# A change to a kernel

A Trainium2 kernel in raw Bass. Each change is traced through the code before it is run; then its result is given, and at the end why.

## The inputs

From the reference program:

~~~python
D_MODEL = 2048
BATCH = 1
SEQ = 512
DEPTH = 2
DEC_BATCH = 8
DEC_SEQ = 1
PAST_LEN = 2048
PAGE_SIZE = 128
N_EVEN = (DEPTH + 1) // 2
N_ODD = DEPTH // 2
BRANCH = D_MODEL // 2
HA = 4
DVA = BRANCH // HA
DKA = DVA // 2
GLA_RANK = 16
GLA_TAU = 16.0
GLA_CHUNK = 64
HB = 4
DVB = BRANCH // HB
DKB = DVB // 2
RET_CHUNK = 128
ROPE_BASE = 10000.0
HC = 8
DC = BRANCH // HC
SB_BLOCK = 128
SB_OFFSET_NEAR = 4.0
SB_OFFSET_FAR = 10.0
DG = 8
DGC = BRANCH // DG
D_CHUNK = 128
RMS_EPS = 1e-6
EVEN_SIZES = (HA * DKA, HA * DKA, HA * DVA, GLA_RANK, HA * DVA, HB * DKB, HB * DKB, HB * DVB, HB * DVB)
ODD_SIZES = (HC * DC, HC * DC, HC * DC, HC * DC, BRANCH, BRANCH, BRANCH)
W_EVEN = HA * DVA + HB * DVB
W_ODD = HC * DC + BRANCH
kernel_name = 'hybrid_gla_retnet_stickbreak_chunkmlp_step'
~~~

The reference program's inputs, by name, type and shape:

~~~text
x_prompt: float32 [1, 512, 2048]
x_sample: float32 [8, 1, 2048]
state_gla: float32 [1, 8, 4, 128, 256]
state_ret: float32 [1, 8, 4, 128, 256]
cache_k: float32 [1, 160, 128, 8, 128]
cache_v: float32 [1, 160, 128, 8, 128]
page_table: int32 [8, 16]
c_prompt: float32 [1, 2048]
c_sample: float32 [8, 2048]
e_norm_g: float32 [1, 2048]
e_w_ada: float32 [1, 2048, 6144]
e_b_ada: float32 [1, 6144]
e_w_in: float32 [1, 2048, 6160]
e_w_a2: float32 [1, 16, 512]
e_b_a: float32 [1, 512]
e_gla_norm_g: float32 [1, 1024]
e_ret_norm_g: float32 [1, 1024]
e_w_out: float32 [1, 2048, 2048]
o_norm_g: float32 [1, 2048]
o_w_ada: float32 [1, 2048, 6144]
o_b_ada: float32 [1, 6144]
o_w_in: float32 [1, 2048, 7168]
o_q_norm_g: float32 [1, 128]
o_k_norm_g: float32 [1, 128]
o_sb_offset: float32 [1, 8]
o_v_norm_g: float32 [1, 1024]
o_w_s: float32 [1, 8, 128, 128]
o_b_s: float32 [1, 8, 128]
o_w_out: float32 [1, 2048, 2048]
~~~

## The kernel

This version passes the check below. Parts that the changes do not touch are left out, as marked.

~~~python
from contextlib import ExitStack
import numpy as np
import concourse.bass as bass
from concourse import mybir
F32 = mybir.dt.float32
F32R = mybir.dt.float32r
I32 = mybir.dt.int32
ALU = mybir.AluOpType
ACT = mybir.ActivationFunctionType
P = 128
D = 2048
KC = D // P
T = 512
NB = 8
N = T + NB
HALF = N // 2
NT = T // P
HEADS = 4
RANK = 16
CH = 64
NCH = T // CH
NPAGE, PAGE, NPOOL = 16, 128, 160
HC = 8
BR = D // 2
EPS = 1e-6
DH = P
SCALE = float(DH) ** -0.5
GELU = 1.5957691216057308
SB_OFF = {0: 0, 1: 512, 3: 896, 2: 1024}
SB_ALL = 1280
BIG = 3.0e38
E_QA, E_KA, E_VA, E_RA, E_GA = 0, 512, 1024, 2048, 2064
E_QB, E_KB, E_VB, E_GB = 3088, 3600, 4112, 5136
O_Q, O_K, O_V, O_G, O_U, O_VD, O_GD = (BR * n for n in range(7))
T_RA, T_L0, T_OUT0, T_L1A, T_L1B, T_OUT1 = 0, 1, 49, 65, 81, 121
TILE, MOD = "tile", "mod"
ADA_ORDER = [MOD] * 32
L0_ORDER = [MOD, TILE, MOD, MOD, TILE, MOD, TILE] * 2
L0_LOADS = [TILE, MOD, TILE, MOD, MOD, TILE, MOD] * 2
L1A_ORDER = [TILE] * 4
# ... lines 41 to 47 stand in the diff
L0_TO, L1A_TO, L1B_TO = [0, 1, 3, 2, 4, 5], [0, 1, 2, 3], [0, 1, 3, 4, 2]
OUT1_FIRST = [(0, 1), (0, 0), (1, 0), (1, 1)]
TAKE1 = [8, 9, 10, 11, 12, 13, 14, 15, 0, 1, 2, 3, 4, 5, 6, 7]
Q_AT, Q_SUM, V_AT = [4, 8, 13, 17], [5, 10, 14, 19], [22, 26, 31, 35]
L1A_STEPS = 36
KEYS0_AT = [23, 24, 24, 25, 25, 28, 28, 29, 30, 30, 31, 33, 33, 34, 34, 35]
KEYS_AT = [1, 3, 4, 5, 7, 8, 9, 10]
C_BADA, C_NORM, C_MIX, C_VN, C_QN, C_KN = (0, 48), (96, 112), 128, 144, 152, 153
def constants():
    c = {}
    c["ident"] = np.eye(P)
    t = np.arange(P)
    same = (t[:, None] // CH) == (t[None, :] // CH)
    mid = (t // CH) * CH + CH // 2 - 1
    upto = (same & (t[:, None] <= t[None, :])).astype(np.float64)
    to_mid = (same & (t[:, None] <= mid[None, :])).astype(np.float64)
    c["cum_mid"] = (upto - to_mid) / 16.0
    small = np.zeros((P, 6))
    for n in range(2):
        m, last = to_mid[:, n * CH], upto[:, n * CH + CH - 1]
        small[:, n], small[:, 2 + n], small[:, 4 + n] = m, last, last - m
# ... lines 69 to 98 left out
def build(nc, a, o, cst):
    ctx = ExitStack()
    with ctx:
        def sb(name, shape, dt=F32):
            return ctx.enter_context(nc.sbuf_tensor(name, shape, dt))
        sems = {}
        def s(name):
            if name not in sems:
                sems[name] = ctx.enter_context(nc.semaphore(name))
            return sems[name]
# ... lines 109 to 167 left out
        wa2 = region(T)[0:RANK + 1, :]
# ... lines 169 to 181 left out
        later = mod[0].rearrange("p c n -> p (c n)")[:, 128:248]
        pair_a = arena[:, t0_at:t0_at + 2 * N]
        pair_b = arena[:, t0_at + 2 * N:t0_at + 4 * N]
        pair_c = arena[:, t0_at + 3 * N:t0_at + 5 * N]
        g01, g23, g45 = (arena[:, 512 + 2 * N * n:512 + 2 * N * n + 2 * N] for n in range(3))
        OS = region(64).rearrange("p (h b) -> p h b", h=HC)
        GS = region(64).rearrange("p (h b) -> p h b", h=HC)
        zs = [region(128), mod[0].rearrange("p c n -> p (c n)")[:, 248:376]]
        zsa = region(128)
        qcol, qrow = za[:, 0:64], za[0:64, 64:64 + P]
        orow = z[:, 0:256]
        eps = sb("eps", [P, 1])
        vla = carry.rearrange("p n d -> p (n d)")
        sda = S[:, 0, 0:32]
        ptab = sb("ptab", [1, NB * NPAGE], I32)
        yrow = arena[0:NB, base:base + D]
        yo = [arena[:, base + D + 512 * n:base + D + 512 * n + 512] for n in range(2)]
        pt = [ctx.enter_context(nc.psum_tensor(f"pt{n}", [P, 2, 512], F32)) for n in range(2)]
        m012 = ctx.enter_context(nc.psum_tensor("m012", [P, 1536], F32))
        m3 = ctx.enter_context(nc.psum_tensor("m3", [P, 512], F32))
# ... lines 202 to 208 stand in the diff
            loads = [k for k in (L0_LOADS if name == "l0" else order) for _ in range(2)]
            turns_of = {k: [u for u, kind in enumerate(kinds) if kind is k] for k in (TILE, MOD)}
            by_load = [turns_of[k][loads[:n].count(k)] for n, k in enumerate(loads)]
            phases[name] = (len(stream), iters, kinds, by_load)
            stream += loads * iters
            slot_of += SLOTS[name] * iters
        def place(name, i, u):
            first, iters, kinds, by_load = phases[name]
            if u < len(kinds):
                return first + i * len(kinds) + by_load.index(u)
            if i + 1 < iters:
                return place(name, i + 1, u - len(kinds))
            return place(list(phases)[list(phases).index(name) + 1], 0, u - len(kinds))
        def by_turn(i, turns, value):
            if isinstance(i, int):
                return value(i)
            lo_, hi_ = turns
            step = value(lo_ + 1) - value(lo_)
            assert all(value(j) == value(lo_) + (j - lo_) * step for j in range(lo_, hi_)), turns
            return i * step + (value(lo_) - lo_ * step)
# ... lines 229 to 235 left out
        def tile_no(name, i, u):
            return number(name, i, u, TILE)
# ... lines 238 to 255 left out
        class Chain:
# ... lines 257 to 260 left out
            def end(self, iters, per):
                assert self.n == per, (self.name, self.n)
                self.base += iters * per
# ... lines 264 to 274 left out
        def _(sp):
# ... lines 276 to 287 left out
                sp.dma_start(raw[:, sl, :].rearrange("p (c n) -> p c n", c=src.shape[1]), src)\
                    .then_inc(s(f"raw{sl}"), 16)
            def load_tile(name, i, u, hh, w, col, turns=None):
                load(name, i, u, w[:, 8 * hh:8 * hh + 8, bass.ds(col, P)], turns)
            def load_mod(name, i, u, n, w, col, turns=None):
                load(name, i, u, w[:, 2 * n:2 * n + 2, bass.ds(col, 512)], turns)
            def weights(name, i, order, w_tile, tile_cols, mods=(), turns=None):
                seen = {TILE: 0, MOD: 0}
                for u in phases[name][3]:
                    kind = order[u // 2]
                    n = seen[kind]
                    seen[kind] += 1
                    if kind is TILE:
                        load_tile(name, i, u, n % 2, w_tile, tile_cols[n // 2], turns)
                    else:
                        w_mod, col = mods[n // 8]
                        load_mod(name, i, u, n % 8, w_mod, col, turns)
            v = {k: a[k][0].rearrange("(c p) n -> p c n", p=P)
                 for k in ("e_w_ada", "o_w_ada", "e_w_in", "o_w_in", "e_w_out", "o_w_out")}
            def ada_loads(units):
                for n in units:
# ... lines 309 to 315 stand in the diff
            for name, k in (("e_norm_g", 16), ("o_norm_g", 16), ("e_gla_norm_g", 8), ("e_ret_norm_g", 8),
# ... lines 317 to 323 stand in the diff
            for k in CHIP[1:-1]:
                const(cm[k][:, :], cst[k])
                ada_loads(range(n, n + 2))
                n += 2
            ada_loads(range(n, 64))
# ... lines 329 to 336 stand in the diff
            def ret_cols(i):
                b = HEADS
                return [i * 256 + (E_VB - 256 * b), i * 256 + (E_VB + P - 256 * b), i * P + (E_KB - P * b),
                        i * P + (E_QB - P * b), i * 256 + (E_GB - 256 * b), i * 256 + (E_GB + P - 256 * b)]
            def mods(i, gate0):
                b = (v["e_w_ada"], i * 512 + 2 * D) if gate0 else (v["o_w_ada"], i * 512 + (2 * D - 512 * HEADS))
                return (v["o_w_ada"], i * 512), b
            weights("l0", 0, L0_ORDER, v["e_w_in"], gla_cols(0), mods(0, True))
            with sp.Fori(1, HEADS) as i:
                weights("l0", i, L0_ORDER, v["e_w_in"], gla_cols(i), mods(i, True), (1, HEADS))
            with sp.Fori(HEADS, 2 * HEADS) as i:
                weights("l0", i, L0_ORDER, v["e_w_in"], ret_cols(i), mods(i, False), (HEADS, 2 * HEADS))
            for u, (t, hh) in enumerate(OUT_FIRST):
                load("out0", 0, u, v["e_w_out"][:, 8 * hh:8 * hh + 8, P * t:P * t + P], None)
            with sp.Fori(1, 8) as j:
                weights("out0", j, OUT_ORDER, v["e_w_out"], [j * 256, j * 256 + P], turns=(1, 8))
            def l1a_cols(j):
                return [(O_Q if j < 2 else O_VD) + (j % 2) * 512 + P * t for t in range(4)]
            for u in range(8):
                t, hh = OUT_FIRST[u] if u < 4 else (u // 2, u % 2)
                load_tile("l1a", 0, u, hh, v["o_w_in"], l1a_cols(0)[t])
# ... lines 358 to 360 left out
            def l1b_load(i, u):
                col = (O_K, O_V, O_GD, O_U, O_G)[u // 2]
                load_tile("l1b", i, u, u % 2, v["o_w_in"], i * P + col, (1, 8))
            def out1_load(u):
                t, hh = OUT1_FIRST[u]
                load("out1", 0, u, v["o_w_out"][:, 8 * hh:8 * hh + 8, P * t:P * t + P], None)
# ... lines 367 to 399 left out
        def split_ahead(order, ahead):
            us = [u for u in range(2 * len(order)) if order[u // 2] is TILE]
            after = us + [2 * len(order) + x for x in ahead]
            return {u: after[k + 2] for k, u in enumerate(us) if k + 2 < len(after)}
        def goes_on(name, order, u):
            return order[u // 2] is TILE or (name == "l0" and u in (7, 21))
# ... lines 406 to 435 left out
        def _(pe):
# ... lines 437 to 441 left out
            def unit_ready(name, i, u):
                n = tile_no(name, i, u)
                pe.wait_ge(s("split_hi"), n + 1)
                pe.wait_ge(s("split_lo"), n + 1)
                return tile_no(name, i if isinstance(i, int) else 0, u) % 2
            def tile_unit(name, i, u, hh, par, stage, mix=None, turn_=None, part=(0, 8), half=None):
                b = unit_ready(name, i, u)
                turn_ = hh if turn_ is None else turn_
                for k in range(*part):
                    c, at = 8 * hh + k, 8 * turn_ + k
                    if stage is not None:
                        pe.wait_ge(s("act_ready"), 16 * stage + at + 1)
                    hi, lo = w_hi[:, b, P * k:P * k + P], w_lo[:, b, P * k:P * k + P]
                    for w, x in ((hi, act_hi), (hi, act_lo), (lo, act_hi)):
                        for h in range(2):
                            last = mm(pt[par][:, h, 0:HALF], w, x[:, c, HALF * h:HALF * h + HALF],
                                      start=(at == 0 and w is hi and x is act_hi), stop=(at == 15 and w is lo))
                    if k % 2 and k < 7:
                        go_on(mix)
                    if k == 3:
                        go_on(half)
                if part[1] == 8:
                    last.then_inc(s("pe_tile"), 1)
                go_on(mix)
# ... lines 466 to 479 left out
            def walk(name, i, order, tile0=None, par0=None, stage=None, group=None, late0=0, mix=None, fine=(), begin=0):
                if not begin:
                    go_on(mix)
                t, m = begin // 2, 0
                fold = None
                for u in range(begin, 2 * len(order)):
                    kind, hh = order[u // 2], u % 2
                    if kind is TILE:
                        if hh == 0:
                            pe.wait_ge(s("evac"), tile0 + t - 1 + (late0 if t == 0 else 0))
                        tile_unit(name, i, u, hh, (par0 + t) % 2, stage if t == 0 else None,
                                  half=mix if u in fine else None)
                        t += hh
                    else:
                        if m % 8 == 0:
                            pe.wait_ge(s("mod_read"), group + m // 8)
                        mod_unit(name, i, u, 2 * (m % 8), M[3])
                        m += 1
                    if fold is not None:
                        mod_fold(fold, M[3])
                        fold = None
                    if kind is MOD and m % 8 == 0:
                        fold = group + (m // 8 - 1)
                    if goes_on(name, order, u):
                        go_on(mix)
# ... lines 505 to 508 left out
            def columns():
                pe.wait_ge(s("first_in"), 16 * NFIRST)
                tr(M[0][:, 0:96], rowa[0:96, :])
                tr(M[0][:, 96:154], rowb[0:58, :]).then_inc(s("cols_t"), 1)
            def x_chunk(c):
                b = c % 2
                if c == 0:
                    pe.wait_ge(s("x_in"), 80)
                if c >= 2:
                    pe.wait_ge(s("xt_a"), c - 1)
                    pe.wait_ge(s("xt_s"), c - 1)
                for t in range(NT):
                    tr(pt[b][:, 0, P * t:P * t + P], xin[:, t, P * c:P * c + P])
                tr(pt[b][:, 1, 0:8], xin[0:NB, 4, P * c:P * c + P]).then_inc(s("xt"), 1)
            def feature_sum(src, big, small_, done):
                mm(big, ones[:, :], src[:, 0:T])
                mm(small_, ones[:, :], src[:, T:N]).then_inc(s(done), 1)
            def ada0(g):
                for u in range(8):
                    if u == 0 and g >= 2:
                        pe.wait_ge(s("mod_read"), g - 1)
# ... lines 530 to 535 stand in the diff
                        x_chunk(2 * u)
                        x_chunk(2 * u + 1)
                    if g == 4 and u == 3:
                        pe.wait_ge(s("x_sq"), 1)
                        feature_sum(tmp[4], M[0], M[1][:, 0:8], "x_ss")
            pe.wait_ge(s("cond"), 1)
# ... lines 542 to 548 stand in the diff
                pe.wait_ge(s("wa2_in"), 32)
                for t in range(3):
                    last = mm(M[t], ra_rows[:, P * t:P * t + P], wa2)
                last.then_inc(s("la_x"), 1)
                yield
                pe.wait_ge(s("la_copied"), 1)
                mm(M[0], ra_rows[:, 3 * P:4 * P], wa2)
                for h in range(HEADS):
                    last = mm(M[1][:, 8 * h:8 * h + 8], wa2[:, P * h:P * h + P], ra_rows[:, T:N])
                last.then_inc(s("la_x"), 1)
                yield
            def first0(i, gla):
                pe.wait_ge(s("evac"), i * 6 + (T_L0 + 2))
                if isinstance(i, int) and i == 0:
                    pe.wait_ge(s("la_copied"), 2)
                    pe.wait_ge(s("const_in"), 16 * NCONST)
                else:
                    pe.wait_ge(s("mixed"), i * 2)
                for t in range(NT):
                    for d in range(2):
                        tr(M[1 + t // 2][:, 256 * (t % 2) + P * d:256 * (t % 2) + P * d + P],
# ... lines 570 to 641 left out
            def l0(i, mix, fine=()):
                walk("l0", i, L0_ORDER, i * 6 + T_L0, 1, group=i * 2 + 8, mix=mix, fine=fine)
                finish(mix)
            l0(0, passed(decay_gates(), first0(0, True)))
            with pe.Fori(1, HEADS) as i:
                l0(i, passed(rest0(i - 1), first0(i, True)))
            l0(HEADS, passed(rest0(HEADS - 1), first0(HEADS, False)))
            with pe.Fori(HEADS + 1, 2 * HEADS - 1) as i:
                l0(i, passed(rest0(i - 1), first0(i, False)))
            rest = rest0(2 * HEADS - 1)
            l0(2 * HEADS - 1, last_passed(rest0(2 * HEADS - 2), first0(2 * HEADS - 1, False), rest), FINE)
            for u, part in ((0, (0, 4)), (0, (4, 8)), (1, (0, 4)), (1, (4, 8)),
                            (2, (0, 6)), (3, (0, 6)), (2, (6, 8)), (3, (6, 8))):
                t, hh = OUT_FIRST[u]
                if hh == 0 and part[0] == 0:
                    pe.wait_ge(s("evac"), T_OUT0 + t - 1)
                tile_unit("out0", 0, u, hh, (T_OUT0 + t) % 2, 1 if t == 0 else None, part=part)
                if u == 0:
                    go_on(rest)
                if u == 1 and part[0] == 0:
                    finish(rest)
            with pe.Fori(1, 8) as j:
                walk("out0", j, OUT_ORDER, j * 2 + T_OUT0, T_OUT0 % 2)
# ... lines 665 to 681 left out
            for u, part in ((0, (0, 8)), (1, (0, 8)), (2, (0, 6)), (3, (0, 6)), (2, (6, 8)), (3, (6, 8))):
                t, hh = OUT_FIRST[u]
                if hh == 0:
                    pe.wait_ge(s("evac"), T_L1A + t - 1)
                tile_unit("l1a", 0, u, hh, (T_L1A + t) % 2, 2 if t == 0 else None, part=part)
            for _ in range(4):
                go_on(mix)
            for j in range(4):
                walk("l1a", j, L1A_ORDER, j * 4 + T_L1A, T_L1A % 2, mix=mix, begin=0 if j else 4)
# ... lines 691 to 778 left out
            def l1b(i, odd):
                mix = mix1(i)
                walk("l1b", i, L1B_ORDER, i * 5 + T_L1B, (T_L1B + odd) % 2, mix=mix)
# ... lines 782 to 806 left out
            for u, (t, hh) in enumerate(OUT1_FIRST):
                if u % 2 == 0:
                    pe.wait_ge(s("evac"), T_OUT1 + t - 1)
                tile_unit("out1", 0, u, hh, (1 + t) % 2, 3 if t == 0 else None, last_pick() if u == 0 else None, u % 2)
                go_on(mix)
            walk("out1", 1, OUT_ORDER, T_OUT1 + 2, 1, mix=turn(1, False))
            with pe.Fori(2, 8) as j:
                walk("out1", j, OUT_ORDER, j * 2 + T_OUT1, 1, mix=turn(j, False))
            transposed(7, 1)
        @block.scalar
        def _(act):
# ... lines 818 to 820 left out
            def hi(name, i, u):
                sl, loaded = unit(name, i, u)
                n = tile_no(name, i, u)
                act.wait_ge(s(f"raw{sl}"), loaded)
                if not (isinstance(n, int) and n < 2):
                    act.wait_ge(s("pe_tile"), n - 1)
                f(w_hi[:, tile_no(name, i if isinstance(i, int) else 0, u) % 2, :], raw[:, sl, :], ACT.Copy).then_inc(s("split_hi"), 1)
            def walk(name, i, order, mix=None, ahead=(0, 1), fine=(), evac=None, par0=0, begin=0):
                if not begin:
                    go_on(mix)
                split = split_ahead(order, ahead)
                for u in range(begin, 2 * len(order)):
                    if u in fine:
                        go_on(mix)
                    if u in split:
                        hi(name, i, split[u])
                    if evac is not None and u % 2:
                        act.wait_ge(s("pe_tile"), tile_no(name, i, u) + 1)
                        evac(u // 2, pt[(par0 + u // 2) % 2][:, :, 0:HALF]).then_inc(s("evac"), 1)
                    if goes_on(name, order, u):
                        go_on(mix)
# ... lines 842 to 845 left out
            def rstd(dst, big, small_, width):
                f(dst[:, 0:T], big, ACT.Ln, scale=1.0 / width, bias=eps[:, 0:1])
                step(f(dst[:, T:N], small_, ACT.Ln, scale=1.0 / width, bias=eps[:, 0:1]))
                return f(dst, dst, ACT.Exp, scale=-0.5)
            def norm_rstd(k):
                act.wait_ge(s("x_ss"), k + 1)
                rstd(tmp[4], M[0], M[1][:, 0:8], D).then_inc(s("x_rs"), 1)
            def norm(k, part):
                act.wait_ge(s("ns"), 4 * k + part + 1)
                cs = slice(4 * part, 4 * part + 4)
                f(act_hi[:, cs, T:N], hs[:, cs, :], ACT.Copy).then_inc(s("ns_hi"), 1)
                for c in range(4 * part, 4 * part + 4):
                    act.wait_ge(s("n_t"), 16 * k + c + 1)
                    f(act_hi[:, c, 0:T], tmp[c % 4][:, 0:T], ACT.Identity, bias=mod[k][:, c, 0:1])\
                        .then_inc(s("act_hi"), 1)
            def take(c):
                f(act_hi[:, c, :], wide[:, c, :], ACT.Copy).then_inc(s("act_hi"), 1)
            for dst, src in ((crow[0:1, :], a["c_prompt"]), (crow[1:9, :], a["c_sample"]),
                             (cm["ident"][:, :], cst["ident"]), (cm["fold9"][:, :], cst["fold9"])):
                act.dma_start(dst, src).then_inc(s("cond_in"), 16)
            for t in range(NT):
# ... lines 867 to 872 stand in the diff
                act.wait_ge(s("xt"), c + 1)
                f(wide[:, c, 0:T], pt[c % 2][:, 0, :], ACT.Copy).then_inc(s("xt_a"), 1)
            act.wait_ge(s("xt_a"), KC)
            act.wait_ge(s("xt_s"), KC)
            for c in range(KC):
                if c >= 2:
                    act.wait_ge(s("x_acc"), c - 1)
# ... lines 880 to 891 stand in the diff
                yield
                act.wait_ge(s("la_abs"), 1)
                step(f(vla, vla, ACT.Exp, scale=-1.0))
                f(vla, vla, ACT.Ln, bias=1.0)
                step(f(sda, sda, ACT.Exp, scale=-1.0))
                f(sda, sda, ACT.Ln, bias=1.0).then_inc(s("la_l"), 1)
                yield
                act.wait_ge(s("sd"), 1)
                f(sdec, sdec, ACT.Exp, scale=1.0 / 16.0).then_inc(s("sdec"), 1)
                act.wait_ge(s("sdec"), 1)
                act.wait_ge(s("la"), 1)
                yield
            def first0(i, gla):
                if gla:
                    f(lah, la[:, :, bass.ds(i * P, P)], ACT.Copy).then_inc(s("lah"), 1)
                act.wait_ge(s("v_t"), i + 1)
                f(vtok[:, 0:2, :], M[1].rearrange("p (t d) -> p t d", t=2), ACT.Copy)
                f(vtok[:, 2:4, :], M[2].rearrange("p (t d) -> p t d", t=2), ACT.Copy).then_inc(s("vtok"), 1)
                yield
                if gla:
# ... lines 912 to 941 left out
            def l0(i, mix, ahead=(2, 3), fine=()):
                walk("l0", i, L0_ORDER, mix, ahead=ahead, fine=fine)
                finish(mix)
            l0(0, passed(decay_gates(), first0(0, True)))
            step.straight()
            with act.Fori(1, HEADS) as i:
                step.body(i, 1, 3)
                l0(i, passed(rest0(i - 1), first0(i, True)))
            step.end(HEADS - 1, 3)
            l0(HEADS, passed(rest0(HEADS - 1), first0(HEADS, False)))
            step.straight()
            with act.Fori(HEADS + 1, 2 * HEADS - 1) as i:
                step.body(i, HEADS + 1, 3)
                l0(i, passed(rest0(i - 1), first0(i, False)))
            step.end(HEADS - 2, 3)
            rest = rest0(2 * HEADS - 1)
            l0(2 * HEADS - 1, last_passed(rest0(2 * HEADS - 2), first0(2 * HEADS - 1, False), rest), (0, 1), FINE)
            act.wait_ge(s("pe_tile"), tile_no("out0", 0, 0))
# ... lines 960 to 967 left out
            hi("out0", 0, 2)
            for c in range(10, 14):
                take(c)
            hi("out0", 0, 3)
# ... lines 972 to 975 left out
            hi("out0", 0, 4)
            hi("out0", 0, 5)
# ... lines 978 to 990 left out
            def out0(j):
                mix = y_squares(j)
                walk("out0", j, OUT_ORDER, mix)
                finish(mix)
            with act.Fori(1, 8) as j:
                out0(j)
            norm_rstd(1)
            for part in range(4):
                norm(1, part)
                if part in (1, 2):
                    hi("l1a", 0, part + 1)
# ... lines 1002 to 1009 left out
            for t in range(2):
                hi("l1a", 0, 4 + t)
                act.wait_ge(s("pe_tile"), tile_no("l1a", 0, 2 + t) + 1)
                evac_l1a(0)(t, pt[(T_L1A + t) % 2][:, :, 0:HALF]).then_inc(s("evac"), 1)
# ... lines 1014 to 1056 left out
            for j in range(4):
                walk("l1a", j, L1A_ORDER, mix, evac=evac_l1a(j), par0=T_L1A % 2, begin=0 if j else 4)
# ... lines 1059 to 1119 left out
            def l1b(i, odd):
                mix = mix1(i, odd)
                walk("l1b", i, L1B_ORDER, mix,
# ... lines 1123 to 1131 left out
            act.wait_ge(s("pe_tile"), tile_no("out1", 0, 0))
# ... lines 1133 to 1155 left out
            walk("out1", 0, OUT_ORDER, rows_out(0, True))
            walk("out1", 1, OUT_ORDER, rows_out(1, False))
            with act.Fori(2, 7) as j:
                walk("out1", j, OUT_ORDER, rows_out(j, False))
            walk("out1", 7, OUT_ORDER, rows_out(7, False), ahead=())
# ... lines 1161 to 1164 left out
        def _(dve):
            step = Chain(dve, "dve_step")
            tt, ts_, stt, copy = dve.tensor_tensor, dve.tensor_scalar, dve.scalar_tensor_tensor, dve.tensor_copy
            def lo(name, i, u):
                sl = unit(name, i, u)[0]
                n = tile_no(name, i, u)
                dve.wait_ge(s("split_hi"), n + 1)
                if not (isinstance(n, int) and n < 2):
                    dve.wait_ge(s("pe_tile"), n - 1)
                b = tile_no(name, i if isinstance(i, int) else 0, u) % 2
                tt(w_lo[:, b, :], raw[:, sl, :], w_hi[:, b, :].bitcast(F32), ALU.subtract)\
                    .then_inc(s("split_lo"), 1)
            def halves(x):
                return x.rearrange("p (a n) -> p a n", a=2)
            def mod_rows(name, i, u, bank):
                dve.wait_ge(s("pe_mod"), mod_no(name, i, u) + 1)
                copy(mrow[:, :], bank[:, :]).then_inc(s("mod_row"), 1)
# ... lines 1182 to 1186 left out
            def walk(name, i, order, evac=None, par0=0, group=None, mods=(), mix=None, ahead=(0, 1), late=None, fine=(),
                     begin=0):
                late = late or {}
                if not begin:
                    go_on(mix)
                t, m = begin // 2, 0
                fold = None
                def read_out(k, u):
                    dve.wait_ge(s("pe_tile"), tile_no(name, i, u) + 1)
                    evac(k, pt[(par0 + k) % 2][:, :, 0:HALF]).then_inc(s("evac"), 1)
                split = split_ahead(order, ahead)
                for u in range(begin, 2 * len(order)):
                    if u in fine:
                        go_on(mix)
                    for k, (at, last) in late.items():
                        if u == at:
                            read_out(k, last)
                    if u in split and name != "l1b":
                        lo(name, i, split[u])
                    if order[u // 2] is TILE and u % 2 == 1:
                        if t not in late and evac is not None:
                            read_out(t, u)
                        t += 1
                    if u in split and name == "l1b":
                        lo(name, i, split[u])
                    if fold is not None:
                        mod_add(group + fold, *mods[fold], M[3])
                        fold = None
                    if order[u // 2] is MOD:
                        m += 1
                        if m % 8 == 0:
                            mod_rows(name, i, u, M[3])
                            fold = m // 8 - 1
                    if goes_on(name, order, u):
                        go_on(mix)
            def norm(k, part):
                dve.wait_ge(s("mod_read"), 24 if k else 2 * part + 2)
                cs, ss = slice(4 * part, 4 * part + 4), slice(16 + 4 * part, 20 + 4 * part)
                g = cols[:, C_NORM[k] + 4 * part:C_NORM[k] + 4 * part + 4].unsqueeze(2).to_broadcast([P, 4, 9])
                step(stt(mod[k][:, ss, :], mod[k][:, ss, :], 1.0, g, ALU.add, ALU.mult))
                dve.wait_ge(s("x_rs"), k + 1)
                h4 = hs[:, cs, :]
                step(tt(h4, wide[:, cs, T:N], tmp[4][:, T:N].unsqueeze(1).to_broadcast([P, 4, NB]), ALU.mult))
                step(tt(h4, h4, mod[k][:, ss, 1:9], ALU.mult))
                tt(h4, h4, mod[k][:, cs, 1:9], ALU.add).then_inc(s("ns"), 1)
                def scaled(c):
                    if c >= 4:
                        dve.wait_ge(s("act_ready"), 32 * k + c - 3)
                    stt(tmp[c % 4][:, 0:T], wide[:, c, 0:T], mod[k][:, 16 + c, 0:1], tmp[4][:, 0:T],
                        ALU.mult, ALU.mult).then_inc(s("n_t"), 1)
                scaled(4 * part)
                dve.wait_ge(s("ns"), 4 * k + part + 1)
                dve.wait_ge(s("ns_hi"), 4 * k + part + 1)
                tt(act_lo[:, cs, T:N], h4, act_hi[:, cs, T:N].bitcast(F32), ALU.subtract)
                for c in range(4 * part, 4 * part + 4):
                    if c + 1 < 4 * part + 4:
                        scaled(c + 1)
                    dve.wait_ge(s("n_t"), 16 * k + c + 1)
                    dve.wait_ge(s("act_hi"), 32 * k + c + 1)
                    stt(act_lo[:, c, 0:T], tmp[c % 4][:, 0:T], mod[k][:, c, 0:1],
                        act_hi[:, c, 0:T].bitcast(F32), ALU.add, ALU.subtract).then_inc(s("act_ready"), 1)
            def take(stage, c, at=None):
                dve.wait_ge(s("act_hi"), 16 * stage + (c if at is None else at) + 1)
                tt(act_lo[:, c, :], wide[:, c, :], act_hi[:, c, :].bitcast(F32), ALU.subtract)\
                    .then_inc(s("act_ready"), 1)
            dve.memset(eps[:, :], EPS)
            dve.memset(ones[:, :], 1.0).then_inc(s("ones"), 1)
            dve.memset(M[2], 0.0)
            step(dve.memset(M[3], 0.0))
            dve.wait_ge(s("ones"), 1)
            dve.wait_ge(s("cond_t"), 1)
            step(copy(csm, M[1][:, 0:144]))
            ts_(csm2, csm, -40.0, None, ALU.max).then_inc(s("cond_cols"), 1)
# ... lines 1260 to 1265 stand in the diff
            def ada0(g):
                mod_rows("ada0", 0, 8 * g + 7, M[2 + g % 2])
                mod_add(g, 0, ADA[g][0] + 4 * ADA[g][1], M[2 + g % 2])
            ada0(0)
            ada0(1)
            for c in range(KC):
                dve.wait_ge(s("xt"), c + 1)
                copy(wide[:, c, T:N], pt[c % 2][:, 1, 0:8]).then_inc(s("xt_s"), 1)
            ada0(2)
            for c in range(KC):
                dve.wait_ge(s("x_sqc"), c + 1)
                if c == 0:
                    copy(tmp[4], tmp[2]).then_inc(s("x_acc"), 1)
                else:
                    dve.wait_ge(s("x_acc"), c)
                    tt(tmp[4], tmp[4], tmp[2 + c % 2], ALU.add).then_inc(s("x_acc" if c < KC - 1 else "x_sq"), 1)
            ada0(3)
            ada0(4)
            norm(0, 0)
            ada0(5)
            norm(0, 1)
# ... lines 1287 to 1298 stand in the diff
                yield
                dve.wait_ge(s("la_x"), 1)
                for t in range(3):
                    last = copy(la[:, t, :], M[t])
                last.then_inc(s("la_copied"), 1)
                yield
                dve.wait_ge(s("la_x"), 2)
                copy(la[:, 3, :], M[0])
                copy(sdec, M[1][:, 0:32]).then_inc(s("la_copied"), 1)
                dve.wait_ge(s("la_copied"), 2)
                laf = la.rearrange("p t k -> p (t k)")
                stt(vla, laf, -1.0, laf, ALU.mult, ALU.max)
                stt(sda, sdec, -1.0, sdec, ALU.mult, ALU.max).then_inc(s("la_abs"), 1)
                yield
                dve.wait_ge(s("la_l"), 1)
                stt(laf, laf, 0.0, vla, ALU.min, ALU.subtract).then_inc(s("la"), 1)
                stt(sdec, sdec, 0.0, sda, ALU.min, ALU.subtract).then_inc(s("sd"), 1)
                dve.wait_ge(s("sd"), 1)
                yield
            step.straight()
            def evac0(i, mixing):
                def evac(k, x):
# ... lines 1321 to 1330 left out
                    d = halves(G[to])
                    return ts_(d, x, SCALE, None, ALU.mult) if to == 2 else copy(d, x)
                return evac
            def first0(i, gla):
                dve.wait_ge(s("v_t"), i + 1)
                copy(srow0, M[0][0:NB, 0:256]).then_inc(s("srow0"), 1)
# ... lines 1337 to 1353 left out
                copy(q32[:, 0:NB], G[2][:, T:N])
# ... lines 1355 to 1420 left out
            def l0(i, mix, mixing, gate0, ahead=(2, 3), fine=()):
                b = (0, i * 4 + 32) if gate0 else (1, i * 4 + (32 - 4 * HEADS))
                walk("l0", i, L0_ORDER, evac0(i, mixing), 1, group=i * 2 + 8, mods=((1, i * 4), b), mix=mix,
                     ahead=ahead, fine=fine)
                finish(mix)
            l0(0, passed(decay_gates(), first0(0, True)), False, True)
            step.straight()
            l0(1, passed(rest0(0), first0(1, True)), True, True)
            step.straight()
            with dve.Fori(2, HEADS) as i:
                step.body(i, 2, 8)
                l0(i, passed(rest0(i - 1), first0(i, True)), True, True)
            step.end(HEADS - 2, 8)
            l0(HEADS, passed(rest0(HEADS - 1), first0(HEADS, False)), True, False)
            step.straight()
            with dve.Fori(HEADS + 1, 2 * HEADS - 1) as i:
                step.body(i, HEADS + 1, 10)
                l0(i, passed(rest0(i - 1), first0(i, False)), True, False)
            step.end(HEADS - 2, 10)
            rest = rest0(2 * HEADS - 1)
            l0(2 * HEADS - 1, last_passed(rest0(2 * HEADS - 2), first0(2 * HEADS - 1, False), rest), True, False,
               (0, 1), FINE)
            step.straight()
            def residual(l, x, j, t, y):
                yt = tmp[t]
                step(copy(halves(yt), x))
# ... lines 1447 to 1451 left out
            def add_squares(j, t, first=False, last=False):
                dve.wait_ge(s("y_sq"), j * 2 + (t + 1))
                if first:
                    copy(tmp[4], tmp[2 + t]).then_inc(s("y_acc"), 1)
# ... lines 1456 to 1471 left out
            def out0(j):
                mix = sums(j, False)
                walk("out0", j, OUT_ORDER, evac_out0(j), T_OUT0 % 2, mix=mix)
                finish(mix)
            def evac_first(t, u):
                dve.wait_ge(s("pe_tile"), tile_no("out0", 0, u) + 1)
                evac_out0(0)(t, pt[(T_OUT0 + t) % 2][:, :, 0:HALF]).then_inc(s("evac"), 1)
# ... lines 1479 to 1483 left out
            lo("out0", 0, 2)
            for c in range(10, 14):
                take(1, c)
            lo("out0", 0, 3)
# ... lines 1488 to 1492 left out
            lo("out0", 0, 4)
            evac_first(1, 3)
            lo("out0", 0, 5)
            add_squares(0, 0, True)
            step.straight()
            with dve.Fori(1, 8) as j:
                step.body(j, 1, 4)
                out0(j)
            step.end(7, 4)
            add_squares(7, 1, last=True)
            for part in range(4):
                norm(1, part)
                if part in (1, 2):
                    lo("l1a", 0, part + 1)
            for t in range(2):
                lo("l1a", 0, 4 + t)
# ... lines 1509 to 1544 left out
            def l1a_mix():
                for n in range(L1A_STEPS):
# ... lines 1547 to 1555 left out
                    if n == Q_SUM[3] + 1:
                        copy(qcol.rearrange("p (b h) -> p h b", b=NB), wide[:, 0:HC, T:N]).then_inc(s("q_n"), 1)
# ... lines 1558 to 1564 left out
            for j in range(4):
                walk("l1a", j, L1A_ORDER, mix=mix, begin=0 if j else 4)
# ... lines 1567 to 1572 left out
            def rows_kept(n):
                dve.wait_ge(s("v_free"), n * 16)
                copy(orow, M[3][:, 0:256]).then_inc(s("orow"), 1)
            def rows_picked(n):
                dve.wait_ge(s("picked"), n)
                copy(OS[:, :, bass.ds(n - 1, 1)].rearrange("p (q e) b -> p e (q b)", e=2),
                     M[3][:, 384:384 + HC].rearrange("p (e q) -> p e q", e=2)).then_inc(s("mixed1"), 1)
            def gate(n):
# ... lines 1581 to 1588 left out
                copy(GS[:, bass.ds(hd, 1), :].rearrange("p c n -> p (c n)"), G[2][:, T:N])
# ... lines 1590 to 1594 left out
            def mix1(i, odd, last=False):
# ... lines 1596 to 1618 left out
                step(copy(later[:, 112:120], zsa[:, 120:128]))
# ... lines 1620 to 1631 left out
                copy(tmp[1], wide[:, bass.ds(i, 1), :].rearrange("p c n -> p (c n)"))
# ... lines 1633 to 1645 left out
                copy(srow[0:NB, 2 * P:3 * P], M[2][0:NB, P:2 * P])
# ... lines 1647 to 1651 left out
                copy(vntok, M[2].rearrange("p (t d) -> p t d", t=NT)).then_inc(s("tok_v"), 1)
# ... lines 1653 to 1658 left out
                copy(srow[0:NB, 0:2 * P], M[2][0:NB, 256:512]).then_inc(s("srow"), 1)
# ... lines 1660 to 1682 left out
            def l1b(i, odd, last=False):
                mix = mix1(i, odd, last)
                walk("l1b", i, L1B_ORDER, None, mix=mix)
# ... lines 1686 to 1690 left out
            dve.wait_ge(s("pe_tile"), tile_no("out1", 0, 0))
# ... lines 1692 to 1700 left out
            def row(j, t):
                dve.wait_ge(s("y1_t"), j * 2 + (t + 1))
                copy(yrow[:, bass.ds(j * 256 + P * t, P)], M[2 + t][0:NB, 0:P]).then_inc(s("ys"), 1)
# ... lines 1704 to 1711 left out
            def out1(j, first=False, ahead=(0, 1)):
# ... lines 1713 to 1718 left out
                walk("out1", j, OUT_ORDER, evac, 1, mix=mix, ahead=ahead)
# ... lines 1720 to 1726 left out
            out1(7, ahead=())
# ... lines 1728 to 1861 left out
_INS = ["x_prompt", "x_sample", "state_gla", "state_ret", "cache_k", "cache_v", "page_table",
        "c_prompt", "c_sample", "e_norm_g", "e_w_ada", "e_b_ada", "e_w_in", "e_w_a2", "e_b_a",
# ... lines 1864 to 1890 left out
~~~

## The check

Each version is built for the chip and then run in the instruction-level simulator with its race detector on. The run must end, and the outputs must be finite and agree with the reference within bounds. A version can fail by a data race, a semaphore race, a deadlock, NaN or inf, wrong values, a read of memory that it has not written, or a refusal by the build. The simulator fills memory that was never written with NaN and refuses most reads of bytes that still belong to an earlier tile.

## Change 1, to the kernel above

~~~diff
--- before.py
+++ after.py
@@ -41,7 +41,7 @@
 L1B_ORDER = [TILE] * 5
 OUT_ORDER = [TILE] * 2
 RING = [1, 2, 3, 4]
-SLOTS = {"ada0": [u % 5 for u in range(64)], "ra": [4, 0], "l0": ([1, 2, 3, 4, 0] * 2 + RING) * 2, "out0": RING,
+SLOTS = {"ra": [0, 1], "ada0": [(2 + u) % 5 for u in range(64)], "l0": ([1, 2, 3, 4, 0] * 2 + RING) * 2, "out0": RING,
          "l1a": RING * 2, "l1b": [1, 2, 3, 4, 0] * 2, "out1": RING}
 ADA = [(16, 0), (0, 0), (16, 1), (0, 1), (16, 2), (0, 2), (16, 3), (0, 3)]
 OUT_FIRST = [(0, 0), (1, 0), (0, 1), (1, 1)]
@@ -202,7 +202,7 @@
         M = [m012[:, 512 * n:512 * n + 512] for n in range(3)] + [m3[:, :]]
         ra_rows = tmp[0][0:RANK + 1, :]
         phases, stream, slot_of = {}, [], []
-        for name, iters, order in (("ada0", 1, ADA_ORDER), ("ra", 1, [TILE]), ("l0", 8, L0_ORDER),
+        for name, iters, order in (("ra", 1, [TILE]), ("ada0", 1, ADA_ORDER), ("l0", 8, L0_ORDER),
                                    ("out0", 8, OUT_ORDER), ("l1a", 4, L1A_ORDER), ("l1b", 8, L1B_ORDER),
                                    ("out1", 8, OUT_ORDER)):
             kinds = [k for k in order for _ in range(2)]
@@ -309,7 +309,9 @@
                     at_, quarter = ADA[n // 8]
                     col, k = at_ * P + 512 * quarter, 2 * (n % 8)
                     load("ada0", 0, n, v["e_w_ada"][:, k:k + 2, col:col + 512], None)
-            ada_loads(range(5))
+            for hh in range(2):
+                load_tile("ra", 0, hh, hh, v["e_w_in"], E_RA)
+            ada_loads(range(3))
             first(rowa[0:48, :], a["e_b_ada"].rearrange("o (r c) -> (o r) c", c=P))
             first(rowa[48:96, :], a["o_b_ada"].rearrange("o (r c) -> (o r) c", c=P))
             at = 0
@@ -317,7 +319,7 @@
                             ("o_v_norm_g", 8), ("o_q_norm_g", 1), ("o_k_norm_g", 1)):
                 first(rowb[at:at + k, :], a[name].rearrange("o (r c) -> (o r) c", c=P))
                 at += k
-            ada_loads(range(5, 24))
+            ada_loads(range(3, 24))
             sp.dma_start(wa2[0:RANK, :], a["e_w_a2"][0]).then_inc(s("wa2_in"), 16)
             sp.dma_start(wa2[RANK:RANK + 1, :], a["e_b_a"]).then_inc(s("wa2_in"), 16)
             n = 24
@@ -329,8 +331,6 @@
             for n, src in enumerate((a["o_sb_offset"][0, :], a["o_w_s"][0, :, 0, 0], a["o_b_s"][0, :, 0])):
                 with nc.allow_non_contiguous_dma(reason="eight scalars"):
                     const(per_head[:, n, :], src.partition_broadcast(P))
-            for hh in range(2):
-                load_tile("ra", 0, hh, hh, v["e_w_in"], E_RA)
             def gla_cols(i):
                 return [i * 256 + E_VA, i * 256 + (E_VA + P), (i + E_KA // P) * P, i * P + E_QA,
                         i * 256 + E_GA, i * 256 + (E_GA + P)]
@@ -530,6 +530,11 @@
                     mod_unit("ada0", 0, 8 * g + u, 2 * u, M[2 + g % 2])
                     if u == 0 and g:
                         mod_fold(g - 1, M[3 - g % 2])
+                    if g == 6 and u % 2:
+                        tile_unit("ra", 0, 0, 0, 0, 0, part=(u // 2, u // 2 + 1))
+                    if g == 7 and u < 6:
+                        k = u + 4
+                        tile_unit("ra", 0, k // 8, k // 8, 0, 0, part=(k % 8, k % 8 + 1))
                     if g == 0 and u == 3:
                         columns()
                     if g == 2:
@@ -542,7 +547,7 @@
             for g in range(8):
                 ada0(g)
             mod_fold(7, M[3])
-            walk("ra", 0, [TILE], 1, 0, stage=0)
+            tile_unit("ra", 0, 1, 1, 0, 0, part=(2, 8))
             def decay_gates():
                 yield
                 pe.wait_ge(s("ra"), 1)
@@ -867,6 +872,8 @@
                 act.dma_start(xin[:, t, :], a["x_prompt"][0, P * t:P * t + P, :]).then_inc(s("x_in"), 16)
             act.dma_start(xin[0:NB, 4, :], a["x_sample"].rearrange("b o d -> (b o) d")).then_inc(s("x_in"), 16)
             act.preload_act_table_set("natural_log_exp_and_others")
+            hi("ra", 0, 0)
+            hi("ra", 0, 1)
             act.wait_ge(s("cond_cols"), 1)
             sigmoid(csm2).then_inc(s("cond_sig"), 1)
             for c in range(KC):
@@ -880,12 +887,10 @@
                 f(tmp[2 + c % 2], wide[:, c, :], ACT.Square).then_inc(s("x_sqc"), 1)
             step.straight()
             norm_rstd(0)
-            for part in range(3):
+            for part in range(4):
                 norm(0, part)
-            hi("ra", 0, 0)
-            hi("ra", 0, 1)
-            norm(0, 3)
-            walk("ra", 0, [TILE], ahead=(2, 3))
+            hi("l0", 0, 2)
+            hi("l0", 0, 3)
             def decay_gates():
                 yield
                 yield
@@ -1260,6 +1265,8 @@
             dve.wait_ge(s("cond_sig"), 1)
             tt(cond[:, :, :], csm.rearrange("p (c n) -> p c n", n=9), csm2.rearrange("p (c n) -> p c n", n=9),
                ALU.mult).then_inc(s("cond"), 1)
+            lo("ra", 0, 0)
+            lo("ra", 0, 1)
             dve.wait_ge(s("cols_t"), 1)
             copy(cols[:, :], M[0][:, 0:154]).then_inc(s("cols"), 1)
             dve.wait_ge(s("cols"), 1)
@@ -1287,12 +1294,13 @@
             norm(0, 2)
             ada0(6)
             ada0(7)
-            lo("ra", 0, 0)
-            lo("ra", 0, 1)
             norm(0, 3)
             dve.memset(q32, 0.0)
             step(dve.memset(ra_rows, 1.0))
-            walk("ra", 0, [TILE], lambda k, x: copy(halves(ra_rows[0:RANK, :]), x[0:RANK]), ahead=(2, 3))
+            lo("l0", 0, 2)
+            dve.wait_ge(s("pe_tile"), tile_no("ra", 0, 1) + 1)
+            copy(halves(ra_rows[0:RANK, :]), pt[0][0:RANK, :, 0:HALF]).then_inc(s("evac"), 1)
+            lo("l0", 0, 3)
             dve.wait_ge(s("evac"), 1)
             dve.engine_nop().then_inc(s("ra"), 1)
             def decay_gates():
~~~

### Trace

1. Inventory of the diff, in order.
   - `SLOTS`: "ra" takes slots [0, 1], "ada0" takes (2 + u) % 5.
   - The phase list: "ra" comes before "ada0".
   - SP: the two ra loads go first, then `ada_loads(range(3))`, later `range(3, 24)`; the old ra loads are removed.
   - PE: ra matmuls into `pt[0]` are cut into parts inside g = 6 and g = 7, with the remainder after `mod_fold(7, M[3])`.
   - ACT: `hi("ra")` moves before the `cond_cols` wait; `hi("l0", 0, 2)` and `hi("l0", 0, 3)` follow all four norms.
   - DVE: `lo("ra")` moves after `cond`; `norm(0, 3)` is followed by memsets, lo, evacuation, lo.

2. Ring continuity. The stream is ra 0, 1 in slots 0, 1; ada0 u = 0, 1, 2 in slots 2, 3, 4; u = 3 in slot 0; u = 31 in slot 3; u = 63 in 65 % 5 = 0. l0 starts at slot 1. The rotation has no gap, and l0 occupies places 66 onward as before. Tile numbers are ra 0, 1 and l0 unit 2 = 2, as before, since ada0 holds no tiles. Mod numbers are unchanged, since ra holds no mods. The slot lists per phase have 2 and 64 entries, matching the kinds.

3. Can SP block before it delivers `rowa`/`rowb`? The first five loads use slots 0, 1, 2, 3, 4, all fresh. The sixth, ada0 u = 3, needs slot 0 back from ra unit 0, so presumably `split_lo` 1; the body of `load` is left out. It is issued after the `first` DMAs, so `first_in` does not depend on it.

4. Is there a cycle around slot 0? PE g = 0, u = 3 runs `mod_unit` and only then `columns()`. That unit needs SP's sixth load, which needs DVE `lo("ra", 0, 0)`. DVE runs that lo before `dve.wait_ge(s("cols_t"), 1)`, and after `cond`. `cond` needs `cond_t` (earlier on PE), `cond_cols` and `cond_sig`. ACT reaches `sigmoid` after the two `hi("ra")`, which need only the first two SP loads. n < 2, so neither hi nor lo waits on `pe_tile`. No cycle closes here; had lo stood after `cols_t`, one would.

5. PE parts. g = 6, u = 1, 3, 5, 7 gives (0,1), (1,2), (2,3), (3,4) of unit 0. g = 7, u = 0..5 gives k = 4..9: parts (4,5) to (7,8) of unit 0, then (0,1), (1,2) of unit 1. The tail gives (2,8). All 16 chunks occur once. `start` holds only for at == 0 (hi, act_hi) in each of two banks, `stop` at 15. `part[1] == 8` is met at k = 7 and in the tail, so `pe_tile` rises to 2, as before.

6. Does the open group suffer from other matmuls? Per the Trainium skill's PSUM page, a first matmul clears the written bits of its own bank and quadrants. `pt[0]` is [P, 2, 512], two whole banks; the mod units and folds are given `M[2]` and `M[3]`, and `feature_sum` `M[0]` and `M[1]`. The `x_chunk` transposes into `pt[0]` are all at g = 2. The group keeps its bits.

7. Is `pt[0]` still being read when g = 6 starts? The last even chunk is 14, and `x_chunk(15)` waits only for `xt_a` and `xt_s` >= 14, which covers chunks 0 to 13. The new matmul waits `act_ready` >= 1. That increment follows DVE's `xt_s` copies and its wait on `x_rs`. ACT gives `x_rs` after `act.wait_ge(s("xt_a"), KC)` and the `xt_s` wait. Both readers are ordered before the write.

8. Deadlock between norms and ada0, g = 6. u = 0 does `mod_fold(5)`, which needs DVE's `mod_rows` of g = 5. DVE reaches it after `ada0(4)` and `norm(0, 0)`. `norm(0, 0)` needs `mod_read` 2 and `x_rs`, whose sum PE issued at g = 4, u = 3. It gives `act_ready` 4; PE needs 1, 2, 3, 4 during g = 6. It holds.

9. g = 7. u = 0 waits `mod_read` >= 6, given by `ada0(5)`, whose fold PE issued at g = 6, u = 0, before any ra part. `mod_fold(6)` needs DVE past `norm(0, 1)` and `norm(0, 2)`, which raise `act_ready` to 12 with no new PE work (`mod_read` 4 and 6 are met). PE needs 5 to 10. The tail needs 11 to 16: `norm(0, 3)` waits `mod_read` 8, hence `mod_fold(7)`, which PE issues before the tail. No cycle.

10. ACT. After norm 3, `hi("l0", 0, 2)` is tile 2, waits `pe_tile` >= 1 (k = 7) and slot 1. That slot was held by ada0 u = 59, used at g = 7, u = 3. `hi("l0", 0, 3)` waits `pe_tile` >= 2 and slot 2 (u = 60). The old `ahead=(2, 3)` gave the same two splits through place("ra", 4) and 5. Could ACT hold back something the PE tail wants? `act_ready` 16 needs only the norms, already issued. Closed.

11. DVE. `step(dve.memset(ra_rows, 1.0))` precedes the evacuation, so row RANK stays 1. `lo("l0", 0, 2)` waits `split_hi` 3 and `pe_tile` 1. The copy waits `pe_tile` 2, reads `pt[0][0:RANK, :, 0:HALF]`, parity 0 as the removed walk had, and increments `evac` once; `ra` follows. `lo("l0", 0, 3)` waits `pe_tile` 2. The removed walk's `evac` >= 0 wait on PE was empty.

12. Are the early writes of `w_hi` and `w_lo` safe? The allocations are left out (lines 109 to 167), so whether `xin`, `crow`, `rowa` or `csm` shares bytes with them cannot be read. Nothing printed says they do: the printed views are carved from `arena`, `z`, `mod` and `tmp`. The raw slots are loaded by the same generic code.

13. Early Copy before the sigmoid: per the Trainium skill's ScalarE page, cheap functions such as copy appear in every table set, so the preloaded set serves it.

14. Weighing. No printed line gives a fault. The riskiest new access is the PE write of `pt[0]` inside g = 6, closed by `pe.wait_ge(s("act_ready"), 16 * stage + at + 1)`; the remaining doubt is an alias of `w_hi`/`w_lo` in unprinted lines. The forecast is a pass.

Verdict before the run: it passes the check (chance of passing: 83 in 100).

### Result

The version passed the check. It also gave the right result on a Trainium2 chip.

## Why change 1 passed

A near version deadlocked:

~~~text
DeadlockException: Deadlock detected!
simulate(): machine quiescent with 53 timeline(s) still parked — deadlock:
  core 0 I-14379: parked on SemWait { wait: SyncWait { sync_type: semaphore, id: 124, ant_name: Some("xt"), wait_mode: sem_ge_imm, wait_value: Some(1), wait_reg: None }, receive_overhead_ns: 8 }
  core 0 I-16138: parked on SemWait { wait: SyncWait { sync_type: semaphore, id: 119, ant_name: Some("cols_t"), wait_mode: sem_ge_imm, wait_value: Some(1), wait_reg: None }, receive_overhead_ns: 7 }
[cut]
~~~

From that version to this one:

~~~diff
--- before.py
+++ after.py
@@ -1266,4 +1266,6 @@
             tt(cond[:, :, :], csm.rearrange("p (c n) -> p c n", n=9), csm2.rearrange("p (c n) -> p c n", n=9),
                ALU.mult).then_inc(s("cond"), 1)
+            lo("ra", 0, 0)
+            lo("ra", 0, 1)
             dve.wait_ge(s("cols_t"), 1)
             copy(cols[:, :], M[0][:, 0:154]).then_inc(s("cols"), 1)
@@ -1272,6 +1274,4 @@
                 mod_rows("ada0", 0, 8 * g + 7, M[2 + g % 2])
                 mod_add(g, 0, ADA[g][0] + 4 * ADA[g][1], M[2 + g % 2])
-            lo("ra", 0, 0)
-            lo("ra", 0, 1)
             ada0(0)
             ada0(1)
~~~

The change makes the two `ra` tiles the first loads of a five-slot ring, so the sixth load, ada0 u = 3, reuses slot 0. That slot is last read by `lo("ra", 0, 0)` on DVE.

On PE, `ada0(0)` runs `mod_unit` for u = 3 before `columns()`, which raises `cols_t`. DVE must therefore run `lo("ra", 0, 0)` before `dve.wait_ge(s("cols_t"), 1)`. The version does so, right after `cond`. The two `hi("ra")` calls that feed it stand before ACT's `cond_cols` wait and need only the first two loads.

The near version put both `lo` calls behind the `cols_t` wait. DVE then waited for `columns()`, PE for the load of u = 3, and SP for the slot that DVE had not released. The message fits: one timeline is parked on `cols_t` >= 1. Another is parked on `xt` >= 1, likely ACT, because `x_chunk` comes only at g == 2. The PE and SP waits are in the cut part, and the body of `load` is left out, so those two links are likely rather than shown.

The deciding rule comes from the code and the message: an in-order engine must release a ring slot before it waits for something that stands behind that slot's next load.

The trace in hindsight. The forecast was right. Step 4 decided it: it placed `lo` before the `cols_t` wait and named the cycle that the other order closes, which the near run confirms. Step 12's "the printed views are carved from `arena`, `z`, `mod` and `tmp`" cannot be read in full from the print: `wa2`, `OS`, `GS` and `zsa` use `region`, `vla` uses `carry` and `sda` uses `S`, whose definitions are left out. The slot numbers, `pe_tile` counts and norm waits recount correctly. Steps 3 and 12 rested on left-out lines, the body of `load` and the allocations. The pass settles the alias doubt on `w_hi` and `w_lo` for this run, and the chip run gave the right result.

To carry over. When loads move to the front of a shared ring, find the first load that reuses their slots and check that the engine releasing each slot does so before any wait whose increment stands behind that load.
